# A change to a kernel

A Trainium2 kernel in Tile for eight cores. Each change is traced through the code before it is run; then its result is given, and at the end why.

## The inputs

From the reference program:

~~~python
D_MODEL = 1024
BATCH = 1
SEQ = 256
DEPTH = 1
N_META = 16
S5_GROUP = 16
S5_GROUPS = 32
S5_WIDTH = S5_GROUP * S5_GROUPS
S5_STATE = 64
DT_MIN = 0.001
DT_MAX = 0.1
HG_HEADS = 4
HG_HEAD_DIM = 128
HG_WIDTH = HG_HEADS * HG_HEAD_DIM
CHUNK = 64
N_BRANCH = 2
IN_WIDTH = S5_WIDTH + 4 * HG_WIDTH + N_BRANCH * D_MODEL
IN_SPLITS = (S5_WIDTH, S5_WIDTH + HG_WIDTH, S5_WIDTH + 2 * HG_WIDTH,
             S5_WIDTH + 3 * HG_WIDTH, S5_WIDTH + 4 * HG_WIDTH)
N_EXPERTS = 32
TOP_K = 4
D_EXPERT = D_MODEL
SWIGLU_ALPHA = 1.702
SWIGLU_LIMIT = 7.0
MOE_BLOCK = 256
EPS = 1e-6
kernel_name = "hybrid_s5_hgrn2_moe_meta"
~~~

The reference program's inputs, by name, type and shape, before any split over the cores:

~~~text
x: bfloat16 [1, 256, 1024]
meta_tokens: bfloat16 [16, 1024]
norm1_gain: bfloat16 [1, 1024]
w_in: bfloat16 [1, 1024, 4608]
s5_lambda_re: bfloat16 [1, 32, 64]
s5_lambda_im: bfloat16 [1, 32, 64]
s5_log_dt: bfloat16 [1, 32]
s5_b_re: bfloat16 [1, 32, 64, 16]
s5_b_im: bfloat16 [1, 32, 64, 16]
s5_c_re: bfloat16 [1, 32, 16, 64]
s5_c_im: bfloat16 [1, 32, 16, 64]
s5_d: bfloat16 [1, 32, 16]
s5_w_glu: bfloat16 [1, 512, 512]
hgrn_lb_logits: bfloat16 [2, 512]
hgrn_norm_gain: bfloat16 [1, 512]
w_branch_s5: bfloat16 [1, 512, 1024]
w_branch_hgrn: bfloat16 [1, 512, 1024]
w_out: bfloat16 [1, 1024, 1024]
norm2_gain: bfloat16 [1, 1024]
w_router: bfloat16 [1, 1024, 32]
b_router: bfloat16 [1, 32]
w_gate_up: bfloat16 [1, 32, 1024, 2048]
b_gate_up: bfloat16 [1, 32, 2048]
w_down: bfloat16 [1, 32, 1024, 1024]
b_down: bfloat16 [1, 32, 1024]
final_norm_gain: bfloat16 [1024]
~~~

## The kernel

This version passes the check below. Parts that the changes do not touch are left out, as marked.

~~~python
import contextlib
import math
import numpy as np
import concourse.bass as bass
from concourse import mybir
ALL = ("core_a", "core_b", "hbm")
F32 = mybir.dt.float32
BF16 = mybir.dt.bfloat16
I32 = mybir.dt.int32
U8 = mybir.dt.uint8
AF = mybir.ActivationFunctionType
OP = mybir.AluOpType
AX = mybir.AxisListType
CAP = 64
REST = 256 - CAP
RING1 = 11
RING2 = 4
T = 272
MAGIC = 12582912.0
TWO_PI = 6.2831845
SEGS = ((64, 0), (32, 512), (32, 768))
NSEG = len(SEGS)
GATHER = dict(repeat="R (q s) f -> S (R q) s f", sizes={"s": 8})
def input_shard_spec():
    return {
        "w_gate_up": (None, ALL, None, None),
        "w_down": (None, ALL, None, None),
        "b_gate_up": (None, ALL, None),
        "s5_lambda_re": (None, ALL, None),
        "s5_lambda_im": (None, ALL, None),
        "s5_log_dt": (None, ALL),
        "s5_b_re": (None, ALL, None, None),
        "s5_b_im": (None, ALL, None, None),
        "s5_c_re": (None, ALL, None, None),
        "s5_c_im": (None, ALL, None, None),
        "s5_d": (None, ALL, None),
        "s5_w_glu": (None, None, ALL),
        "w_branch_s5": (None, None, ALL),
        "w_branch_hgrn": (None, None, ALL),
        "w_out": (None, None, ALL),
        "hgrn_norm_gain": (None, ALL),
        "norm2_gain": (None, None),
        "w_router": (None, ALL, None),
    }
def _tables():
    p = np.arange(128)
    f = {}
    f["bmask"] = np.stack([(g == 2 * j + p // 64) for j in range(2) for g in range(4)], 1)
    f["cmaskC"] = np.stack([((p // 16) == 2 * j + g) for j in range(2) for g in range(2)], 1)
    f["cmask"] = np.stack([(p // 32 == c) for c in range(4)], 1)
    off, cols, o = {}, [], 0
    for k, v in f.items():
        off[k] = (o, o + v.shape[1])
        o += v.shape[1]
        cols.append(v.astype(np.float32))
    f32 = np.concatenate(cols, 1)
    return f32, off
def kernel(tc, ins, outs):
    nc = tc.nc
    out = outs[0]
    f32np, foff = _tables()
    t_f32 = nc.inline_tensor(f32np, name="tab_f32")
    V, S, G, PE, SP = nc.vector, nc.scalar, nc.gpsimd, nc.tensor, nc.sync
    def act(out, in_, func, **kw):
        return S.activation(out, in_, func, **kw)
    def tt(out, a, b, op, eng=None):
        return (eng or V).tensor_tensor(out=out, in0=a, in1=b, op=op)
    def ts(out, a, s1, s2, op0, op1=None, eng=None):
        if op1 is None:
            return (eng or V).tensor_scalar(out=out, in0=a, scalar1=s1, scalar2=None, op0=op0)
        return (eng or V).tensor_scalar(out=out, in0=a, scalar1=s1, scalar2=s2, op0=op0, op1=op1)
    def stt(out, a, s, b, op0, op1, **kw):
        return V.scalar_tensor_tensor(out=out, in0=a, scalar=s, in1=b, op0=op0, op1=op1, **kw)
    es = contextlib.ExitStack()
    with es:
        cp = es.enter_context(tc.sbuf_pool(name="const", bufs=1))
        wp = es.enter_context(tc.sbuf_pool(name="wts", bufs=RING1))
        pp = es.enter_context(tc.psum_pool(name="ps", bufs=8))
        def ct(shape, dt, name):
            return cp.tile(shape, dt, name=name)
        def ps(shape, name, dt=F32):
            return pp.tile(shape, dt, name=name, tag="ps")
        y1all = ct([64, 8, 256], BF16, "y1all")
        p2all = ct([128, 8, 256], BF16, "p2all")
        mall = ct([128, 8, 256], BF16, "mall")
        h1all = ct([128, 8, 256], BF16, "h1all")
        lgall = ct([128, 8, 66], F32, "lgall")
        rsall = [ct([128, 8, 2 * w], BF16, f"rsall{q}") for q, (w, _) in enumerate(SEGS)]
        h2all = [ct([128, 8 + 2 * (q == NSEG - 1), w + 2], F32, f"h2all{q}") for q, (w, _) in enumerate(SEGS)]
        exch = [y1all, p2all, mall, h1all, *rsall, *h2all, lgall]
        es.enter_context(tc.manual_schedule())
        cc = es.enter_context(
            tc.collective(
                replica_groups=[list(range(8))], shared_outs=[t[:] for t in exch], sems=5 + 2 * NSEG
            )
        )
        S.preload_act_table_set("exp_and_others")
        tcol = ct([128, T], F32, "tcol")
        G.iota(tcol[:], pattern=[[1, T]], base=0, channel_multiplier=0, allow_small_or_imprecise_dtypes=True)
        pcol = ct([128, 1], F32, "pcol")
        G.iota(pcol[:], pattern=[[0, 1]], base=0, channel_multiplier=1, allow_small_or_imprecise_dtypes=True)
        xr = ct([128, 2, 1024], BF16, "xr")
        xin = ins["x"][0].rearrange("(t p) c -> t p c", p=128)
        SP.dma_start(out=xr[:, 0], in_=xin[0])
        cf = ct([128, f32np.shape[1]], F32, "cf")
        SP.dma_start(out=xr[:, 1], in_=xin[1])
        wo = ct([128, 8, 128], BF16, "wo")
        SP.dma_start(out=wo[:], in_=ins["w_out"][0].rearrange("(p s) c -> p s c", s=8))
        gq = ct([20, 128], BF16, "gq")
        S.dma_start(out=gq[16:18], in_=ins["s5_lambda_re"][0].rearrange("(j g) p -> j (g p)", j=2))
        S.dma_start(out=gq[18:20], in_=ins["s5_lambda_im"][0].rearrange("(j g) p -> j (g p)", j=2))
        xm = ct([16, 1024], BF16, "xm")
        S.dma_start(out=xm[:], in_=ins["meta_tokens"][:, :])
        S.dma_start(out=gq[0:8], in_=ins["norm1_gain"][0].rearrange("(k p) -> k p", p=128))
        S.dma_start(out=gq[8:16], in_=ins["norm2_gain"][0].rearrange("(k p) -> k p", p=128))
        ldq = ct([2, 2], BF16, "ldq")
        G.dma_start(out=ldq[:], in_=ins["s5_log_dt"][0].rearrange("(j g) -> j g", j=2))
        wglu = ct([64, 8, 64], BF16, "wglu")
        G.dma_start(out=wglu[:], in_=ins["s5_w_glu"][0].rearrange("(p s) c -> p s c", s=8))
        G.dma_start(out=cf[:], in_=t_f32[:, :])
        pid = SP.partition_id()
        pidv = V.partition_id()
        hd = (pid // 2) * 128
        own = pid * 64
        oth = hd + 64 - (pid % 2) * 64
        def C(name):
            a, b = foff[name]
            return cf[:, a:b]
        esA = contextlib.ExitStack()
        sp = esA.enter_context(tc.sbuf_pool(name="work", bufs=1))
        def wt(shape, dt, name, tag=None):
            return sp.tile(shape, dt, name=name, tag=tag or name)
        wi = wt([128, 8, 768], BF16, "wi", tag="wi")
        win = ins["w_in"][0].rearrange("(k p) c -> p k c", p=128)
        segs = [
            (0, own, 64),
            (64, 2048 + own, 64),
            (256, 1024 + hd, 128),
            (128, 512 + hd, 128),
            (640, 1536 + oth, 64),
            (704, 1536 + own, 64),
            (384, 2560 + pid * 128, 128),
            (512, 3584 + pid * 128, 128),
        ]
        br = ct([128, 2, 16], BF16, "br")
        bi = ct([128, 2, 16], BF16, "bi")
        cr_ = ct([64, 64], BF16, "cr_")
        ci_ = ct([64, 64], BF16, "ci_")
        lbq = ct([2, 128], BF16, "lbq")
        for i, (c0, src, n) in enumerate(segs):
            SP.dma_start(out=wi[:, :, c0 : c0 + n], in_=win[:, :, bass.ds(src, n)])
            if i == 2:
                SP.dma_start(out=br[:], in_=ins["s5_b_re"][0].rearrange("(j g) p h -> (g p) j h", j=2))
                SP.dma_start(out=bi[:], in_=ins["s5_b_im"][0].rearrange("(j g) p h -> (g p) j h", j=2))
            if i == 4:
                SP.dma_start(out=cr_[:], in_=ins["s5_c_re"][0].rearrange("g h p -> (g h) p"))
                SP.dma_start(out=ci_[:], in_=ins["s5_c_im"][0].rearrange("g h p -> (g h) p"))
            if i == 2:
                SP.dma_start(out=lbq[:], in_=ins["hgrn_lb_logits"][:, bass.ds(hd, 128)])
        hown = ct([128, 2, 128], BF16, "hown")
        wb = ct([128, 8, 128], BF16, "wb")
        SP.dma_start(out=wb[0:64], in_=ins["w_branch_s5"][0].rearrange("(p s) c -> p s c", s=8))
        SP.dma_start(out=wb[64:128], in_=ins["w_branch_hgrn"][0].rearrange("(p s) c -> p s c", s=8))
        wr = ct([128, 32], BF16, "wr")
        g2o = ct([128, 1], BF16, "g2o")
        row = ct([1, 160], BF16, "row")
        gfbr = ct([128, 160], BF16, "gfbr")
        gfo, brt = gfbr[:, 0:128], gfbr[:, 128:160]
        bgu = ct([8, 4, 256], BF16, "bgu")
        bdn = ct([32, 128], BF16, "bdn")
        pidg = G.partition_id()
        def late_loads():
            G.dma_start(out=wr[:], in_=ins["w_router"][0])
            G.dma_start(out=row[:, 128:160], in_=ins["b_router"][0].rearrange("(o c) -> o c", o=1))
            G.dma_start(out=bgu[:], in_=ins["b_gate_up"][0].rearrange("e (j r) -> j e r", j=8))
            o = 0
            for w, c in SEGS:
                sl = bass.ds(pidg * w + c, w)
                G.dma_start(out=bdn[:, o : o + w], in_=ins["b_down"][0][:, sl])
                G.dma_start(out=row[:, o : o + w], in_=ins["final_norm_gain"][sl].rearrange("(o c) -> o c", o=1))
                o += w
        stream, slots = [], []
        def paced(dst, src):
            d = SP.dma_start(out=dst, in_=src)
            if len(stream) >= 4:
                tc.add_manual_dep(
                    d.ins,
                    stream[-4].ins.name,
                    mybir.DependencyInfo(mybir.DependencyClass.Sync, mybir.DependencyReason.DATA),
                    reason="pace",
                )
            stream.append(d)
        def load_slot(i, pool, tag):
            e, q = divmod(i, 6)
            w = pool.tile([128, 4096], BF16, name="w", tag=tag)
            if q < 4:
                v = w[:].rearrange("p (k c) -> p k c", k=2)
                for k in range(2):
                    r = 256 * q + 128 * k
                    for h in range(2):
                        c = slice(1024 * h, 1024 * h + 1024)
                        paced(v[:, k, c], ins["w_gate_up"][0, e, r : r + 128, c])
            elif e < 3:
                v = w[:].rearrange("p (j c) -> p j c", j=4)
                for j in range(4):
                    r = 512 * (q - 4) + 128 * j
                    paced(v[:, j, :], ins["w_down"][0, e, r : r + 128, :])
            else:
                v = w[:].rearrange("p (j c) -> p j c", j=8)
                src = ins["w_down"][0, e].rearrange("(j p) c -> p j c", p=128)
                if q == 4:
                    pieces = [(a, a + 2, 0, 512) for a in range(0, 8, 2)]
                else:
                    pieces = [(0, 4, 0, 256), (4, 8, 0, 256), (0, 4, 256, 512), (4, 6, 256, 512), (6, 8, 256, 512)]
                for a, b, c, d in pieces:
                    paced(v[:, a:b, c:d], src[:, a:b, 512 * (q - 4) + c : 512 * (q - 4) + d])
            slots.append(v)
        for i in range(RING1):
            load_slot(i, wp, "w")
        identb = ct([128, 128], BF16, "identb")
        ones = ct([128, 128], BF16, "ones")
        eps = ct([128, 1], F32, "eps")
        rmask = ct([128, T], F32, "rmask")
        warm = ct([128, 512], BF16, "warm")
        V.memset(ones[:], 1.0)
        V.memset(warm[:], 0.0)
        V.memset(eps[:], 1e-6)
        quarter = ct([128, 1], F32, "quarter")
        V.memset(quarter[:], 0.25)
        V.memset(rmask[:], 1.0)
        V.memset(rmask[:, 0:1], 0.0)
        V.memset(rmask[:, 16:272].rearrange("p (c l) -> p c l", l=32)[:, :, 0:1], 0.0)
        ssq = ct([128, 3], F32, "ssq")
        V.memset(ssq[:], 1.0)
        mhalf = ct([128, 3], F32, "mhalf")
        mone = ct([128, 3], F32, "mone")
        V.memset(mhalf[:], -0.5)
        V.memset(mone[:], -1.0)
        pm = ct([2, 1], BF16, "pm")
        ts(pm[:], pcol[0:2], -2.0, 1.0, OP.mult, OP.add)
        ts(identb[:], tcol[:, 0:128], pcol[:], None, OP.is_equal)
        def warm_at(tile_, n):
            w = tile_[:].rearrange("p a b -> p (a b)")
            for _ in range(n):
                PE.matmul(w, ones[:], warm[:], start=True, stop=True)
        def warm_pe(n):
            w_ps = ps([128, 512], "w_ps")
            for _ in range(n):
                PE.matmul(w_ps[:], ones[:], warm[:], start=True, stop=True)
        warm_pe(5)
        ldb = ct([2, 2, 64], BF16, "ldb")
        V.tensor_copy(out=ldb[:], in_=ldq[:].unsqueeze(2).to_broadcast([2, 2, 64]))
        gt_ps = ps([128, 22], "gt_ps", BF16)
        PE.transpose(gt_ps[:, 0:20], gq[:], identb[0:20, 0:20])
        PE.transpose(gt_ps[:, 20:22], ldb[:].rearrange("p g c -> p (g c)"), identb[0:2, 0:2])
        g12 = ct([128, 22], F32, "g12")
        warm_pe(7)
        lr, li, ldt = g12[:, 16:18], g12[:, 18:20], g12[:, 20:22]
        junk = wt([128, 1024], BF16, "junk", tag="x2b")
        junk2 = wt([128, 1024], BF16, "junk2", tag="x2a")
        s_ = {}
        def sm(name, n=2):
            s_[name] = wt([128, n], F32, "s5_" + name)
            return s_[name][:]
        dt, x_, th, e_, tx = sm("dt"), sm("x"), sm("th"), sm("e"), sm("tx")
        tu, nn, tri, trs = sm("tu"), sm("nn"), sm("tri", 6), sm("trs", 6)
        tur = tri[:, 0:2]
        sinw, cosw, shw = trs[:, 0:2], trs[:, 2:4], trs[:, 4:6]
        r1 = ct([128, 3], F32, "r1")
        act(junk[:], xr[:, 0], AF.Square, accum_out=ssq[:, 0:1])
        S.copy(out=g12[:], in_=gt_ps[:])
        act(dt, ldt, AF.Exp)
        act(junk[0:16], xm[:], AF.Square, accum_out=ssq[0:16, 2:3])
        stt(junk2[:], xr[:, 1], 1.0, xr[:, 1], OP.mult, OP.mult, accum_out=ssq[:, 1:2])
        m_, m2, rec, lrr, lii = sm("m"), sm("m2"), sm("rec"), sm("lrr"), sm("lii")
        lam_ops = [
# ... lines 277 to 312 left out
            act(ph[:, j, :], tcol[:], AF.Copy, scale=tur[:, j : j + 1])
            act(ph[:, 2 + j, :], tcol[:], AF.Identity, scale=tur[:, j : j + 1], bias=quarter[:])
        em1 = sm("em1")
        ts(em1, e_, 1.0, None, OP.add, eng=G)
        tt(em1, em1, tx, OP.mult, eng=G)
        rr = sm("rr")
        ts(rr, em1, 1.0, None, OP.add, eng=G)
        nr = sm("nr")
        tt(nr, em1, cosw, OP.mult, eng=G)
        sh2 = sm("sh2")
        tt(sh2, shw, shw, OP.mult, eng=G)
        ts(sh2, sh2, -2.0, None, OP.mult, eng=G)
        tt(nr, sh2, nr, OP.add, eng=G)
        ni = sm("ni")
        tt(ni, rr, sinw, OP.mult, eng=G)
        a1, a2, cre, cim = sm("a1"), sm("a2"), sm("cre"), sm("cim")
        a3, a4 = sm("a3"), sm("a4")
        tt(a1, nr, lrr, OP.mult, eng=G)
        tt(a2, ni, lii, OP.mult, eng=G)
        tt(a3, ni, lrr, OP.mult, eng=G)
        tt(a4, nr, lii, OP.mult, eng=G)
        tt(cre, a1, a2, OP.add, eng=G)
        tt(cim, a3, a4, OP.subtract, eng=G)
        bbr = wt([128, 2, 16], F32, "bbr")
        bbi = wt([128, 2, 16], F32, "bbi")
        tmpb = wt([128, 2, 16], F32, "tmpb")
        tmpc = wt([128, 2, 16], F32, "tmpc")
        def b16(a):
            return a.unsqueeze(2).to_broadcast([128, 2, 16])
        tt(tmpb[:], bi[:], b16(cim), OP.mult, eng=G)
        tt(bbr[:], br[:], b16(cre), OP.mult, eng=G)
        tt(bbr[:], bbr[:], tmpb[:], OP.subtract, eng=G)
        tt(tmpc[:], br[:], b16(cim), OP.mult, eng=G)
        tt(bbi[:], bi[:], b16(cre), OP.mult, eng=G)
        tt(bbi[:], bbi[:], tmpc[:], OP.add, eng=G)
        bd = wt([128, 2, 2, 64], BF16, "bd")
        bm = C("bmask").rearrange("p (j g) -> p j g", j=2)
        for j in range(2):
            for c, src in enumerate((bbr, bbi)):
                tt(
                    bd[:, j, c, :].rearrange("p (g h) -> p g h", g=4),
                    src[:, j, :].unsqueeze(1).to_broadcast([128, 4, 16]),
                    bm[:, j, :].unsqueeze(2).to_broadcast([128, 4, 16]),
                    OP.mult,
                    eng=G,
                )
        dsk = ct([64, 1], BF16, "dsk")
        G.dma_start(out=dsk[:], in_=ins["s5_d"][0].rearrange("g (h o) -> (g h) o", o=1))
        hgain = ct([128, 1], BF16, "hgain")
        G.dma_start(out=hgain[64:128, :], in_=ins["hgrn_norm_gain"][0].rearrange("(c o) -> c o", o=1))
        cx = wt([64, 2, 4, 64], BF16, "cx")
        for c, src in enumerate((cr_, ci_)):
            tt(
                cx[:, c],
                src[:].unsqueeze(1).to_broadcast([64, 4, 64]),
                C("cmaskC")[0:64].unsqueeze(2).to_broadcast([64, 4, 64]),
                OP.mult,
                eng=G,
            )
        asb = wt([128, 2, 128], BF16, "asb")
        G.memset(asb[:], 0.0)
        xg = wt([128, 8, T], BF16, "xg")
        tps = [ps([128, 2, T], "tp", BF16) for _ in range(4)]
        for i, (n, lo) in enumerate(((128, 16), (128, 144), (16, 0))):
            for k in range(8):
                src = xn[:, i, 128 * k : 128 * k + 128] if n == 128 else xnm[:, 128 * k : 128 * k + 128]
                PE.transpose(tps[k // 2][:, k % 2, lo : lo + n], src, identb[0:n, 0:n])
        for k in range(4):
            act(xg[:, k], tps[k // 2][:, k % 2], AF.Copy, scale=g12[:, k : k + 1])
        for k in (4, 6):
            tt(
                xg[:, k : k + 2], tps[k // 2][:],
                g12[:, k : k + 2].unsqueeze(2).to_broadcast([128, 2, T]), OP.mult,
            )
        ts(pn[:], ph[:], MAGIC, MAGIC, OP.add, OP.subtract)
        tt(ph[:], ph[:], pn[:], OP.subtract)
        def proj(c0, m, lo, name, p=None, ks=range(8)):
            p = p if p is not None else ps([m, T - lo], name)[:]
            for k in ks:
                PE.matmul(p, wi[:, k, c0 : c0 + m], xg[:, k, lo:T], start=(k == 0), stop=(k == 7))
            return p
        uo = proj(0, 128, 0, "uo")
        uT = wt([64, T], BF16, "uT")
        S.copy(out=uT[:], in_=uo[0:64, :])
        tab = wt([128, 4, T], F32, "tab")
        act(tab[:], ph[:], AF.Sin, scale=TWO_PI)
        S.preload_act_table_set("exp_and_others")
        tabb = wt([128, 4, 256], BF16, "tabb")
        lbt = ct([128, 5], F32, "lbt")
        bt_ps = ps([64, 4, 128], "bt_ps", BF16)
        for j in range(2):
            for c in range(2):
                PE.transpose(bt_ps[:, 2 * j + c, :], bd[:, j, c, :], identb[:])
        bt = wt([64, 4, 128], BF16, "bt")
        V.tensor_copy(out=bt[:], in_=bt_ps[:])
        f_ps = proj(256, 128, 0, "f_ps", ks=range(2))
        bu = []
        for i in range(4):
            b = ps([128, T], "bu")
            PE.matmul(b[:], bt[:, i, :], uT[:], start=True, stop=True)
            bu.append(b)
        lb_ps = ps([128, 1], "lb_ps")
        PE.matmul(lb_ps[:], lbq[:], pm[:], start=True, stop=True)
        act(lbt[:, 1:2], lb_ps[:], AF.Tanh, scale=0.5)
        proj(256, 128, 0, "f_ps", f_ps, range(2, 8))
        W = [wt([128, 4, T], F32, "W0", tag="bigA"), wt([128, 4, T], F32, "W1", tag="bigB")]
        for j in range(2):
            cj, sj = tab[:, 2 + j, :], tab[:, j, :]
            tt(W[j][:, 0], bu[2 * j][:], cj, OP.mult)
            tt(W[j][:, 1], bu[2 * j + 1][:], sj, OP.mult)
            tt(W[j][:, 0], W[j][:, 0], W[j][:, 1], OP.add, eng=G)
            tt(W[j][:, 2], bu[2 * j + 1][:], cj, OP.mult)
            tt(W[j][:, 3], bu[2 * j][:], sj, OP.mult)
            tt(W[j][:, 2], W[j][:, 2], W[j][:, 3], OP.subtract, eng=G)
        G.tensor_copy(out=tabb[:], in_=tab[:, :, 16:])
        thf = wt([128, T], F32, "thf")
        act(thf[:], f_ps, AF.Tanh, scale=0.5)
        tho = wt([128, 256], F32, "tho")
        act(tho[64:128], uo[64:128, 16:], AF.Tanh, scale=0.5)
        sgo = wt([128, 256], F32, "sgo")
        q_ps = proj(128, 128, 16, "q_ps")
        qT = wt([128, 256], F32, "qT")
        thq = wt([128, 256], F32, "thq")
        act(thq[:], q_ps, AF.Tanh, scale=0.5)
        ts(lbt[:, 2:3], lbt[:, 1:2], -0.25, 0.25, OP.mult, OP.add)
        ts(lbt[:, 3:4], lbt[:, 2:3], -1.0, 1.0, OP.mult, OP.add)
        ts(lbt[:, 4:5], lbt[:, 2:3], -1.0, None, OP.mult)
        fT = wt([128, T], F32, "fT")[:]
        kT = wt([128, T], F32, "kT")[:]
        ts(fT, thf[:], lbt[:, 2:3], lbt[:, 3:4], OP.mult, OP.add)
        ts(kT, thf[:], lbt[:, 4:5], lbt[:, 2:3], OP.mult, OP.add, eng=G)
        stt(sgo[64:128], tho[64:128], 1.0, uo[64:128, 16:], OP.add, OP.mult)
        stt(qT[:], thq[:], 1.0, q_ps, OP.add, OP.mult)
        zz = [wt([128, 2, T], BF16, "zz0"), wt([128, 2, T], BF16, "zz1")]
        for j in range(2):
            rb = rr[:, j : j + 1].to_broadcast([128, T])
            for c in range(2):
                V.tensor_tensor_scan(
                    out=zz[j][:, c], data0=rb, data1=W[j][:, 2 * c], initial=0.0, op0=OP.mult, op1=OP.add
                )
        v_ps = ps([128, 3, 128], "v_ps")
        for i, (n, lo) in enumerate(((128, 16), (128, 144), (16, 0))):
            for k in range(8):
                PE.matmul(
                    v_ps[0:n, i, :], xg[:, k, lo : lo + n], wi[:, k, 640:768],
                    start=(k == 0), stop=(k == 7),
                )
        vn = wt([128, 3, 128], BF16, "vn")
        S.copy(out=vn[:, 0:2], in_=v_ps[:, 0:2])
        S.copy(out=vn[0:16, 2], in_=v_ps[0:16, 2])
        g_ps = ps([128, 2, 256], "g_ps")
        for i in range(2):
            proj(384 + 128 * i, 128, 16, "g", g_ps[:, i, :])
        ct_ps = ps([128, 4, 64], "ct_ps", BF16)
        for c in range(2):
            for j in range(2):
                PE.transpose(
                    ct_ps[:, 2 * c + j, :],
                    cx[:, c, 2 * j : 2 * j + 2, :].rearrange("p a b -> p (a b)"),
                    identb[0:64, 0:64],
                )
        ctr = wt([128, 2, 64], BF16, "ctr")
        nct = wt([128, 4, 64], BF16, "nct")
        S.copy(out=ctr[:], in_=ct_ps[:, 0:2, :])
        S.mul(nct[:], ct_ps[:], -1.0)
        gth = wt([128, 2, 256], F32, "gth")
        act(gth[:], g_ps[:], AF.Tanh, scale=0.5)
        hgt = wt([128, 9, T], F32, "hgt", tag="wi")
        lf, bT, e1, e2, exq, exk, exb, ro = (hgt[:, i, :] for i in range(8))
        S.preload_act_table_set("natural_log_exp_and_others")
        act(lf, fT, AF.Ln)
        late_loads()
        pr = [wt([128, 4, 256], BF16, "pr0"), wt([128, 4, 256], BF16, "pr1")]
        y_ps = ps([64, 256], "y_ps")
        n = 0
        for j in range(2):
            cj, sj = tabb[:, 2 + j, :], tabb[:, j, :]
            zr, zi = zz[j][:, 0, 16:], zz[j][:, 1, 16:]
            tt(pr[j][:, 0], zr, cj, OP.mult)
            tt(pr[j][:, 1], zi, sj, OP.mult)
            tt(pr[j][:, 2], zr, sj, OP.mult)
            tt(pr[j][:, 3], zi, cj, OP.mult)
            for q, w in enumerate((ctr[:, j], nct[:, j], nct[:, 2 + j], nct[:, 2 + j])):
                PE.matmul(y_ps[:], w, pr[j][:, q, :], start=(n == 0), stop=(n == 7))
                n += 1
        xo_ps = ps([128, 2, 128], "xo_ps", BF16)
        G.tensor_copy(out=hown[:], in_=xr[:, :, bass.ds(pidg * 128, 128)])
        for t in range(2):
            PE.transpose(xo_ps[:, t, :], hown[:, t, :], identb[:])
        xoT = ct([128, 256], BF16, "xoT")
        S.copy(out=xoT[:].rearrange("p (t c) -> p t c", t=2), in_=xo_ps[:])
        wrf = ct([128, 32], F32, "wrf")
        V.tensor_copy(out=g2o[:], in_=g12[:, bass.ds(pidv + 8, 1)])
        tt(wrf[:], wr[:], g2o[:].to_broadcast([128, 32]), OP.mult)
        usb = ct([128, 128], BF16, "usb")
        ts(usb[:], tcol[:, 0:128], pcol[:], None, OP.is_gt)
        am = ct([128, 4, 32], U8, "am")
        stt(
            am[:], tcol[:, 0:128].rearrange("p (c l) -> p c l", c=4), pcol[:],
            C("cmask").unsqueeze(2).to_broadcast([128, 4, 32]), OP.is_ge, OP.mult,
        )
        bone = ct([8, 8, CAP], BF16, "bone")
        V.tensor_copy(out=bone[:], in_=identb[0:8, 0:8].unsqueeze(2).to_broadcast([8, 8, CAP]))
        warm_pe(16)
        vb = wt([128, 2, 4, 128], BF16, "vb", tag="x4")
        for t in range(2):
            tt(
                vb[:, t],
                vn[:, t, :].unsqueeze(1).to_broadcast([128, 4, 128]),
                C("cmask").unsqueeze(2).to_broadcast([128, 4, 128]),
                OP.mult,
                eng=G,
            )
        V.tensor_tensor_scan(out=bT, data0=rmask[:], data1=lf, initial=0.0, op0=OP.mult, op1=OP.add)
        b3 = bT[:, 16:].rearrange("p (c l) -> p c l", l=32)
        e13 = e1[:, 0:256].rearrange("p (c l) -> p c l", l=32)
        tt(e13, b3, b3[:, :, 15:16].to_broadcast([128, 8, 32]), OP.subtract)
        ts(e1[:, 0:256], e1[:, 0:256], 80.0, -80.0, OP.min, OP.max)
        tt(
            e2[:, 16:].rearrange("p (c l) -> p c l", l=32),
            b3[:, :, 31:32].to_broadcast([128, 8, 32]), b3, OP.subtract, eng=G,
        )
        tt(e2[:, 0:16], bT[:, 15:16].to_broadcast([128, 16]), bT[:, 0:16], OP.subtract, eng=G)
        act(exq[:, 0:256], e1[:, 0:256], AF.Exp)
        act(exk[:, 0:256], e1[:, 0:256], AF.Exp, scale=-1.0)
        yf = wt([64, 256], F32, "yf")
        yc = wt([64, 256], F32, "yc")
        y3 = wt([64, 256], F32, "y3")
        stt(yf[:], uT[:, 16:], dsk[:], y_ps[:], OP.mult, OP.add)
        ts(yc[:], yf[:], -7.4, None, OP.max)
        tt(y3[:], yc[:], yc[:], OP.mult)
        ts(y3[:], y3[:], 0.044715, 1.0, OP.mult, OP.add)
        tt(y3[:], y3[:], yc[:], OP.mult)
        act(y3[:], y3[:], AF.Exp, scale=-2.0 * math.sqrt(2.0 / math.pi))
        act(y3[:], y3[:], AF.Ln, bias=1.0)
        act(y3[:], y3[:], AF.Exp, scale=-1.0)
        act(e2, e2, AF.Exp)
        act(exb[:, 0:256], bT[:, 16:], AF.Exp)
        qd = wt([128, 256], BF16, "qd")
        kd = wt([128, 256], BF16, "kd")
        qi = wt([128, 256], BF16, "qi")
        ko = wt([128, T], BF16, "ko")
        tt(qd[:], qT[:], exq[:, 0:256], OP.mult)
        tt(kd[:], kT[:, 16:], exk[:, 0:256], OP.mult)
        p1 = wt([64, 256], BF16, "p1")
        tt(p1[:], yf[:], y3[:], OP.mult)
        tt(ko[:], kT, e2, OP.mult)
        cc.remote_dma_broadcast_einops(y1all[:], p1[:], remote_sem=cc.sems[0], **GATHER)
        cc.wait_inc(cc.sems[0], 16, acquire=[y1all[:]])
        tt(qi[:], qT[:], exb[:, 0:256], OP.mult, eng=G)
        a_ps = ps([128, 2, 128], "a_ps")
        for t in range(2):
            sl = slice(128 * t, 128 * t + 128)
            PE.matmul(a_ps[:, t], kd[:, sl], qd[:, sl], start=True, stop=True)
        kot_ps = ps([128, 3, 128], "kot_ps", BF16)
        PE.transpose(kot_ps[:, 0, :], ko[:, 16:144], identb[:])
        PE.transpose(kot_ps[:, 1, :], ko[:, 144:272], identb[:])
        PE.transpose(kot_ps[0:16, 2, :], ko[:, 0:16], identb[:])
        kot = wt([128, 3, 128], BF16, "kot")
        S.copy(out=kot[0:16, 2, :], in_=kot_ps[0:16, 2, :])
        S.copy(out=kot[:, 0:2, :], in_=kot_ps[:, 0:2, :])
        for t in range(2):
            V.copy_predicated(out=asb[:, t, :], mask=am[:].rearrange("p c l -> p (c l)"), data=a_ps[:, t])
        kvm = ps([128, 128], "kvm")
        PE.matmul(kvm[:], kot[0:16, 2, :], vn[0:16, 2, :], start=True, stop=True)
        kvs = []
        for t in range(2):
            kv = ps([128, 4, 128], "kv")
            PE.matmul(
                kv[:].rearrange("p c e -> p (c e)"), kot[:, t, :],
                vb[:, t].rearrange("p c e -> p (c e)"), start=True, stop=True,
            )
            kvs.append(kv)
        st = wt([128, 8, 128], F32, "st", tag="bigA")
        sb = wt([128, 8, 128], BF16, "sb", tag="x2b")
        V.tensor_copy(out=st[:, 0], in_=kvm[:])
        exb3 = exb[:, 0:256].rearrange("p (c l) -> p c l", l=32)
        o_ps = ps([128, 256], "o_ps")
        for t in range(2):
            PE.matmul(
                o_ps[:, 128 * t : 128 * t + 128], vn[:, t, :], asb[:, t, :],
                start=(t == 0), stop=False, skip_group_check=True,
            )
        z_ps = ps([64, 256], "z_ps")
        zc = wt([64, 256], F32, "zc")
        def step(c):
            stt(st[:, c + 1], st[:, c], exb3[:, c, 31:32], kvs[c // 4][:, c % 4], OP.mult, OP.add)
        def inter(c):
            S.copy(out=sb[:, c], in_=st[:, c] if c else kvm[:])
            PE.matmul(
                o_ps[:, 32 * c : 32 * c + 32], sb[:, c], qi[:, 32 * c : 32 * c + 32],
                start=False, stop=(c == 7), skip_group_check=True,
            )
        for c in range(5):
            step(c)
            warm_pe(1)
            inter(c)
        for r in range(8):
            PE.matmul(z_ps[:], wglu[:, r, :], y1all[:, r, :], start=(r == 0), stop=(r == 7))
        for c in range(5, 8):
            if c < 7:
# ... lines 614 to 631 left out
        for h in (slice(0, 64), slice(64, 128)):
            cc.remote_dma_broadcast_einops(p2all[h], p2[h], remote_sem=cc.sems[1], **GATHER)
        cc.wait_inc(cc.sems[1], 32, acquire=[p2all[:]])
        warm_pe(12)
        bs_ps = ps([128, 256], "bs_ps")
        bh_ps = ps([128, 256], "bh_ps")
        for r in range(8):
            PE.matmul(bs_ps[:], wb[0:64, r, :], p2all[0:64, r, :], start=(r == 0), stop=(r == 7))
        for r in range(8):
            PE.matmul(bh_ps[:], wb[64:128, r, :], p2all[64:128, r, :], start=(r == 0), stop=(r == 7))
        mg = wt([128, 256], BF16, "mg")
        stt(gth[:, 0], gth[:, 0], 1.0, bs_ps[:], OP.add, OP.mult)
        stt(gth[:, 1], gth[:, 1], 1.0, bh_ps[:], OP.add, OP.mult)
        tt(mg[:], gth[:, 0], gth[:, 1], OP.add)
        cc.remote_dma_broadcast_einops(mall[:], mg[:], remote_sem=cc.sems[2], **GATHER)
        cc.wait_inc(cc.sems[2], 16, acquire=[mall[:]])
        esA.close()
        sp = es.enter_context(tc.sbuf_pool(name="work2", bufs=1, reuse_waits="tile"))
# ... lines 650 to 656 left out
        for r in range(8):
            PE.matmul(dt_ps[:], wo[:, r, :], mall[:, r, :], start=(r == 0), stop=(r == 7))
        h1T = wt([128, 256], F32, "h1T")
        stt(h1T[:], dt_ps[:], 0.5, xoT[:], OP.mult, OP.add)
# ... lines 661 to 668 left out
        for t in range(2):
            for r in range(8):
                PE.matmul(
                    dh_ps[:, t, :], mall[:, r, 128 * t : 128 * t + 128], wo[:, r, :],
                    start=(r == 0), stop=(r == 7),
                )
        lgm = wt([128, 66], F32, "lgm")
        V.tensor_copy(out=lgm[:], in_=lg_ps[:].rearrange("p t c -> p (t c)"))
        cc.remote_dma_broadcast_einops(lgall[:], lgm[:], remote_sem=cc.sems[4], repeat="R p f -> S p R f")
        h1o = wt([128, 256], BF16, "h1o")
        stt(
            h1o[:], dh_ps[:].rearrange("p t c -> p (t c)"), 0.5,
            hown[:].rearrange("p t c -> p (t c)"), OP.mult, OP.add,
        )
        cc.remote_dma_broadcast_einops(h1all[:], h1o[:], remote_sem=cc.sems[3], repeat="R p f -> S p R f")
        cc.wait_inc(cc.sems[4], 16, acquire=[lgall[:]])
        cc.wait_inc(cc.sems[3], 16, acquire=[h1all[:]])
        bg_ps = ps([128, 3, 2, 8], "bg_ps", BF16)
        for e in range(3):
# ... lines 688 to 699 left out
        V.tensor_reduce(
            out=lgs[:].rearrange("p t c -> p (t c)"),
            in_=lgall[:].rearrange("p r x -> p x r"),
            axis=AX.X, op=OP.add,
        )
# ... lines 705 to 744 left out
        xe = wt([128, 8, 4, CAP], BF16, "xe")
        h13 = h1all[:].rearrange("p r (t c) -> p r t c", t=2)
        for k in range(8):
            x_ps = ps([128, 4 * CAP], "x_ps")
            for t in range(2):
                rhs = sel[:, t].rearrange("p e c -> p (e c)")
                PE.matmul(x_ps[:], h13[:, k, t, :], rhs, start=(t == 0), stop=(t == 1))
            dst = xe[:, k].rearrange("p e c -> p (e c)")
            if k % 2:
                act(dst, x_ps[:], AF.Copy, scale=g12[:, 8 + k : 9 + k])
            else:
                ts(dst, x_ps[:], g12[:, 8 + k : 9 + k], None, OP.mult)
        ct_ps2 = ps([128, 4], "ct_ps2")
        for t in range(2):
# ... lines 759 to 776 left out
        for q, (w, c) in enumerate(SEGS):
            b = 128 // w
            hv = h1all[:, c // 128 : (c + 8 * w) // 128].rearrange("p k (t b c) -> p k t b c", t=2, b=b)
            for t in range(2):
                V.tensor_copy(
# ... lines 782 to 806 left out
        def bias_terms():
            bt_ps2 = ps([128, 2, 128], "bt_ps2")
            for t in range(2):
                PE.matmul(bt_ps2[:, t, :], wlT[:, t, :], bdn[:], start=True, stop=True)
            for q, (w, _) in enumerate(SEGS):
                o = (0, 64, 96)[q]
                V.tensor_copy(out=h1s[q][:, 1], in_=bt_ps2[:, :, o : o + w])
        def gate_up(e, middle):
# ... lines 815 to 818 left out
            for k in range(8):
# ... lines 820 to 822 left out
                for j in range(8):
                    for q, dst in enumerate((g, u)):
                        PE.matmul(
                            dst[:, j, :], w[:, q, 128 * j : 128 * j + 128], xe[:, k, e, :],
                            start=(k == 0 and j == 0), stop=(k == 7), skip_group_check=True,
                        )
            ga = sp.tile([128, 8, CAP], F32, name="ga")
            up = sp.tile([128, 8, CAP], F32, name="up")
            th_ = sp.tile([128, 8, CAP], F32, name="th_")
            hd_ = sp.tile([128, 8, CAP], BF16, name="hd_", bufs=2)
            tmps.append((ga, up, th_))
            for q, (dst, src) in enumerate(((ga, g), (up, u))):
                b = bgT[:, e, q, :].unsqueeze(2).to_broadcast([128, 8, CAP])
                tt(dst[:], src[:], b, OP.add)
                if q == 0:
                    ts(ga[:], ga[:], 7.0, None, OP.min)
# ... lines 839 to 843 left out
        def gate_up_last(middle):
# ... lines 845 to 867 left out
            ga = sp.tile([128, 8, CAP], F32, name="ga")
            up = sp.tile([128, 8, CAP], F32, name="up")
            th_ = sp.tile([128, 8, CAP], F32, name="th_")
            hd_ = sp.tile([128, 8, CAP], BF16, name="hd_", bufs=2)
# ... lines 872 to 887 left out
        def overflow(fb, cpt, tmp):
            groups = [(a, min(128, REST - a)) for a in range(0, REST, 128)]
            def flat(tile_, n):
                return tile_[:].rearrange("p a b c -> p (a b c)")[:, 0:n]
            s0 = flat(selw, 2 * REST).rearrange("p (t c) -> p t c", t=2)
            sl2 = flat(sel, 2 * REST).rearrange("p (t c) -> p t c", t=2)
            cw2 = flat(sel0, 512).rearrange("p (q t c) -> p q t c", q=2, t=2)
            xe2 = p2all[:, :, 0:REST]
            hd2 = wt([128, 8, REST], BF16, "hd2")
            ga2, up2, th2 = (x[:].rearrange("p a b -> p (a b)")[:, 0:REST] for x in tmp)
            ye2 = wt([128, 2, 256], BF16, "ye2")
            wq = mall[:]
            rke = wt([128, 2, 2], F32, "rke")
            hk = wt([128, 256], BF16, "hk")
# ... lines 902 to 904 left out
            with tc.For_i(0, 4, 1) as e:
# ... lines 906 to 917 left out
                with tc.For_i(0, 8, 1) as k:
                    xp = fb[:, 0:REST]
                    V.tensor_copy(out=hk[:].unsqueeze(1), in_=h1all[:, bass.ds(k, 1), :])
                    V.tensor_copy(out=gk[:], in_=g12[:, bass.ds(k + 8, 1)])
                    for t in range(2):
                        PE.matmul(xp, hk[:, 128 * t : 128 * t + 128], sl2[:, t], start=(t == 0), stop=(t == 1))
                    ts(xe2[:, bass.ds(k, 1), :], xp.unsqueeze(1), gk[:], None, OP.mult)
                with tc.For_i(0, 8, 1) as j:
# ... lines 926 to 932 left out
                    gu2 = [fb[:, 0:REST], fb[:, REST : 2 * REST]]
                    for q, dst in enumerate(gu2):
                        for k in range(8):
                            w = wq[:, k, :].rearrange("p (c two) -> p two c", two=2)[:, q, :]
                            PE.matmul(dst, w, xe2[:, k, :], start=(k == 0), stop=False)
                        PE.matmul(
                            dst,
                            bge[:].rearrange("p (r two) -> p two r", two=2)[:, q, :],
                            bj[:],
# ... lines 942 to 967 left out
        class Down:
            def __init__(self, e, hd_):
                self.e, self.hd, self.tmp = e, hd_, tmps[-1]
            def mm(self):
                yT = self.yT = ps([128, 8, CAP], "yT")
                for j in range(8):
                    w = slots[6 * self.e + 4 + j // 4][:, j % 4, :]
                    for m in range(8):
                        PE.matmul(
                            yT[:, m, :], w[:, 128 * m : 128 * m + 128], self.hd[:, j, :],
                            start=(j == 0 and m == 0), stop=(j == 7), skip_group_check=True,
                        )
                self.ys = sp.tile([128, 8, CAP], BF16, name="ys")
                V.tensor_copy(out=self.ys[:, 0:4], in_=yT[:, 0:4])
                S.copy(out=self.ys[:, 4:8], in_=yT[:, 4:8])
            def tr(self):
                lo = CAP * (self.e % 2)
                ty = self.ty = ps([128, 8, 128], "ty", BF16)
                for m in range(8):
                    PE.transpose(ty[lo : lo + CAP, m, :], self.ys[:, m, :], identb[:])
                yv = yes[self.e // 2][lo : lo + CAP].rearrange("p (m c) -> p m c", m=8)
                V.tensor_copy(out=yv[:, 0:4], in_=ty[lo : lo + CAP, 0:4])
                S.copy(out=yv[:, 4:8], in_=ty[lo : lo + CAP, 4:8])
        def acc(q, t):
            return accs[(q, t)][:]
        def combine(pair, ye, q, first, last):
            w, c = SEGS[q]
            for t in range(2):
                if first:
                    accs[(q, t)] = ps([128, 8 * w], "acc")
                PE.matmul(
                    acc(q, t), cw[:, pair, t, :], ye[:, c : c + 8 * w],
                    start=first, stop=last, skip_group_check=True,
                )
# ... lines 1002 to 1015 left out
            def weights(q, js):
                for j in js:
                    for m in range(ms[q]):
                        PE.matmul(
                            yT[q][:, m, :], slots[22 + q][:, j, 128 * m : 128 * m + 128], hd_[:, j, :],
                            start=(j == 0 and m == 0), stop=(j == 7), skip_group_check=True,
                        )
            def turn(q):
                for m in range(ms[q]):
                    PE.transpose(ty[q][CAP:128, m, :], ys[q][:, m, :], identb[:])
                o = 512 * q
                yv = ye[CAP:128, o : o + 128 * ms[q]].rearrange("p (m c) -> p m c", m=ms[q])
                S.copy(out=yv, in_=ty[q][CAP:128, 0 : ms[q]])
            def tokens(js):
                for j in js:
                    PE.matmul(
                        yc[CAP:128, :], hd_[:, j, :], slots[23][:, j, 256:512], start=(j == 0), stop=(j == 7)
                    )
# ... lines 1034 to 1048 left out
        def send_part(q):
            w, _ = SEGS[q]
            part = wt([128, 8, 2, w], BF16, f"part{q}", tag=("ga", "th_", "up")[q])
            for t in range(2):
                src = acc(q, t).rearrange("p (s c) -> p s c", s=8)
                (V.tensor_copy if t == (q < 2) else S.copy)(out=part[:, :, t, :], in_=src)
            cc.remote_dma_broadcast_einops(
                rsall[q][:], part[:].rearrange("p s t c -> p s (t c)"),
                remote_sem=cc.sems[5 + q], rearrange="R p S f -> S p R f",
            )
        D = [Down(0, gate_up(0, {}))]
# ... lines 1060 to 1066 left out
        D.append(Down(3, gate_up(3, {4: D[2].mm, 6: D[2].tr})))
        for q in range(NSEG):
            combine(0, yes[0], q, True, False)
        S.preload_act_table_set("natural_log_exp_and_others")
# ... lines 1071 to 1074 left out
        def red(q, t):
            return r_ps[q][:, t, :] if q == 1 else r_ps[q][t][:]
        def partials(q):
            w = SEGS[q][0]
            cc.wait_inc(cc.sems[5 + q], 16, acquire=[rsall[q][:]])
            terms = [h1s[q][:, i].rearrange("p t c -> p (t c)") for i in range(2)]
            terms += [rsall[q][:, c, :] for c in range(8)]
            if q == 1:
                dsts = [(r_ps[q][:].rearrange("p t c -> p (t c)"), 0, 2 * w)]
            else:
                dsts = [(red(q, t), w * t, w) for t in range(2)]
            for dst, o, n in dsts:
                for i in range(10):
                    PE.matmul(
                        dst, identb[:], terms[i][:, o : o + n], start=(i == 0), stop=(i == 9),
                    )
        def message(q):
# ... lines 1092 to 1100 left out
            if q == 1:
                tt(hv, r_ps[q][:], g.unsqueeze(1).to_broadcast([128, 2, w]), OP.mult)
            cc.remote_dma_broadcast_einops(
                h2all[q][:, 0:8], ms2[q][:], remote_sem=cc.sems[5 + NSEG + q], repeat="R p f -> S p R f"
            )
        partials(0)
# ... lines 1107 to 1113 left out
        for q, (w, _) in enumerate(SEGS):
            cc.wait_inc(cc.sems[5 + NSEG + q], 16, acquire=[h2all[q][:, 0:8]])
            w2 = SEGS[2][0]
            dst = h2all[2][:, 8 + q, w2 : w2 + 2] if q < 2 else ss3[:]
            V.tensor_reduce(
                out=dst, in_=h2all[q][:, :, w : w + 2].rearrange("p r x -> p x r"), axis=AX.X, op=OP.add
            )
        act(r3[:], ss3[:], AF.Ln, scale=1.0 / 1024, bias=eps[:])
        act(r3[:], r3[:], AF.Exp, scale=-0.5)
        ot = wt([128, 2, 1024], BF16, "ot", tag="ex")
        for t in range(2):
            for q in (0, 2, 1):
                w, c = SEGS[q]
                dst = ot[:, t, c : c + 8 * w].rearrange("p (r c) -> p r c", r=8)
                src = h2all[q][:, 0:8, 0:w].bitcast(BF16)[:, :, w * t : w * t + w]
                if q == 1:
                    act(dst, src, AF.Copy, scale=r3[:, t : t + 1])
                else:
                    ts(dst, src, r3[:, t : t + 1], None, OP.mult)
                if q != 2:
                    sl = slice(512 * q, 512 * q + 512)
                    SP.dma_start(out=out[0, 128 * t : 128 * t + 128, sl], in_=ot[:, t, sl])
~~~

## The check

Each version is built for the chip and then run in the instruction-level simulator with its race detector on. The run must end, and the outputs must be finite and agree with the reference within bounds. A version can fail by a data race, a semaphore race, a deadlock, NaN or inf, wrong values, a read of memory that it has not written, or a refusal by the build. The simulator fills memory that was never written with NaN and refuses most reads of bytes that still belong to an earlier tile. Tile gives a tile its slot at its first write; tiles of one tag take their slots in the order in which the code first writes them, while other ready work may be reordered; a deadlock over slots is found when the kernel is built.

## Change 1, to the kernel above

~~~diff
--- before.py
+++ after.py
@@ -2,6 +2,7 @@
 import math
 import numpy as np
 import concourse.bass as bass
+from concourse.libnrt import PhysicalAddress, get_dma_mask_from_physical, logical_to_physical_core_id
 from concourse import mybir
 ALL = ("core_a", "core_b", "hbm")
 F32 = mybir.dt.float32
@@ -87,11 +88,12 @@
         lgall = ct([128, 8, 66], F32, "lgall")
         rsall = [ct([128, 8, 2 * w], BF16, f"rsall{q}") for q, (w, _) in enumerate(SEGS)]
         h2all = [ct([128, 8 + 2 * (q == NSEG - 1), w + 2], F32, f"h2all{q}") for q, (w, _) in enumerate(SEGS)]
-        exch = [y1all, p2all, mall, h1all, *rsall, *h2all, lgall]
+        vx = ct([128, 3, 128], BF16, "vx")
+        exch = [vx, y1all, p2all, mall, h1all, *rsall, *h2all, lgall]
         es.enter_context(tc.manual_schedule())
         cc = es.enter_context(
             tc.collective(
-                replica_groups=[list(range(8))], shared_outs=[t[:] for t in exch], sems=5 + 2 * NSEG
+                replica_groups=[list(range(8))], shared_outs=[t[:] for t in exch], sems=6 + 2 * NSEG
             )
         )
         S.preload_act_table_set("exp_and_others")
@@ -123,6 +125,14 @@
         hd = (pid // 2) * 128
         own = pid * 64
         oth = hd + 64 - (pid % 2) * 64
+        def swap(dst, src, sem):
+            for arm in tc.SwitchCoreId([mybir.EngineType.Pool], n=128):
+                peer = PhysicalAddress.from_phys(logical_to_physical_core_id(arm.logical ^ 1))
+                cc.remote_dma(
+                    dst, src, remote_sem=cc.sems[sem], pid=peer.pnc, routing_id=peer.rid,
+                    dma_engine_mask=get_dma_mask_from_physical(arm.pa.phys, peer.phys),
+                )
+            cc.wait_inc(cc.sems[sem], 16, acquire=[dst])
         def C(name):
             a, b = foff[name]
             return cf[:, a:b]
@@ -460,6 +470,7 @@
         vn = wt([128, 3, 128], BF16, "vn")
         S.copy(out=vn[:, 0:2], in_=v_ps[:, 0:2])
         S.copy(out=vn[0:16, 2], in_=v_ps[0:16, 2])
+        swap(vx[:, 0:2].rearrange("p a b -> p (a b)"), vn[:, 0:2].rearrange("p a b -> p (a b)"), 11)
         g_ps = ps([128, 2, 256], "g_ps")
         for i in range(2):
             proj(384 + 128 * i, 128, 16, "g", g_ps[:, i, :])
~~~

### Trace

1. Hunks in order.
 - Import: adds `PhysicalAddress`, `get_dma_mask_from_physical`, `logical_to_physical_core_id`.
 - Buffers: adds `vx = ct([128, 3, 128], BF16, "vx")` in pool "const", 3*128*2 = 768 bytes per partition. It goes first in `exch`, and so in `shared_outs`. `sems` goes from 5+6 = 11 to 6+6 = 12.
 - Helper `swap`: a switch over core ids on the Pool engine, one `cc.remote_dma` per arm to `arm.logical ^ 1`, then `cc.wait_inc(cc.sems[sem], 16, acquire=[dst])`.
 - Call: after the two `vn` copies, `swap(vx[:, 0:2]..., vn[:, 0:2]..., 11)`. It reads `vn` and writes the peer's `vx`. No PSUM tile is added.

2. Does index 11 collide with another semaphore of `cc`? The fixed uses are `cc.sems[0]` to `cc.sems[4]`. `cc.sems[5 + q]` gives 5, 6, 7 for q = 0, 1, 2. `cc.sems[5 + NSEG + q]` gives 8, 9, 10. Index 11 is the twelfth semaphore, exactly what `6 + 2 * NSEG` allots. No other printed line names it, and `swap` is called once, so one message per core meets one wait.

3. Is the expected count of 16 consistent with the message? The existing broadcasts wait for 16 with eight senders, which is 2 per sender; `p2all` sends two halves and waits for 32, which is 2*8*2. The new message has one sender and waits for 16. The Trainium skill's page on DMA states that a transfer's full completion is 16, with participating engines each posting and the remainder being made up on the hardware path; on the Pool path all 16 post. A point-to-point transfer contributing 16 fits that rule. What `dma_engine_mask` does to the count is not stated there. If a mask restricted the engines without making up the remainder, the wait would hang; no printed line shows that. This stays open as a residual risk.

4. Are the pairs symmetric? For logical core 0 the arm computes 1, and for core 1 it computes 0. For core 4 it gives 5, and for core 7 it gives 6. The map is an involution over 0..7, so every core receives exactly one message and none leaves the group of eight. The switch with n=128 covers larger ids, but only the arm of the running core executes. The peer's physical id and routing id come from the same `peer` object, and the mask from both physical ids.

5. Can the two cores of a pair wait on each other for ever? The send needs `vn`, written by `S.copy(out=vn[:, 0:2], in_=v_ps[:, 0:2])`, which needs `v_ps`, `xg` and `wi`. None of these depends on a remote message: the first existing remote wait is `cc.wait_inc(cc.sems[0], 16, acquire=[y1all[:]])`, much later. Within `swap` the send is written before the wait. Both cores therefore reach the send with no cross-core condition except buffer readiness, announced through `shared_outs`. The cycle does not form.

6. Does the Pool queue lose something when it stops here? Pool work before the call includes `kT`, the `W` combinations and `tabb`. After it come `late_loads()`, the `hown` copy and `vb`. The peer's send needs none of the Pool work after its own call. Even with the wait on Pool, these operations are only delayed.

7. Are the shapes legal? `vx[:, 0:2].rearrange("p a b -> p (a b)")` is [128, 256] BF16, contiguous 512 bytes per partition. The source view of `vn` has the same shape and dtype. Both are SBUF, so the rule that DMA cannot touch PSUM is met; no cast and no accumulate is asked. Partitions come from dim 0 alone on both sides.

8. Does the DMA read all of `vn` as written data? `S.copy` writes `vn[:, 0:2]` on 128 partitions from `v_ps[0:128, 0]` and `v_ps[0:128, 1]`, both filled by the n = 128 trips. The third block is written on only 16 partitions, but the swap does not send it. No unwritten byte is read.

9. Who reads `vx`? No printed line after the call reads it; the matmuls into `o_ps` still use `vn[:, t, :]`, and `vb` is built from `vn`. `vx[:, 2]` is neither written nor read. `oth`, the column loads and the 128-wide V projection all stay. Values flowing to the outputs are thus unchanged, including on a wrong peer.

10. Is anything racing with the arriving write? `vx` has its own const slot, `bufs=1`, never reused, with no local writer. The remote write is its only access apart from the acquire and its listing in `shared_outs`.

11. Does a later tile overwrite `vn` while the DMA is still reading it? `vn` lives in pool "work", which closes at `esA.close()`. Pool "work2" uses `reuse_waits="tile"`, so new tiles wait on the accessors of the old ones. The own wait on semaphore 11 reports the arriving message, not the departing one, so the closure rests on the tracked send. `p1`, `p2` and `mg` lie in that pool as send sources too, but a broadcast is not the same call. In addition the peer's wait on 11 stands in the code before its `p1`, `p2` and `mg` sends, and `mall` is awaited before the pool closes. This gap is narrow.

12. Is a crossbar transpose in flight beside the remote write, the hang that the Trainium skill describes in its page on hangs? The printed transposes are `PE.transpose`, on the tensor engine; no DMA transpose appears.

13. Is there space? The growth is 768 bytes in the const pool. A total cannot be formed because tiles of "work" and "work2" are among the left-out lines. Small growth makes refusal unlikely but not excluded.

14. Left-out lines (in combine_setup, down_last, gate_up, gate_up_last, message, overflow and elsewhere) cannot be checked for a use of index 11 or `vx`; the diff alters none of them.

15. Weighing: no fault follows from a printed line. The riskiest new access is the pairwise remote write into `vx`, closed by its own slot in `shared_outs`, its own semaphore 11 and the send-before-wait order. Residual risks are the masked engine count against 16 (hang) and space (refusal). The forecast is that the version passes, with outputs unchanged.

Verdict before the run: it passes the check (chance of passing: 68 in 100).

### Result

The version passed the check.

## Why change 1 passed

A near version read memory that it had not written, or went out of bounds:

~~~text
concourse.bass_interp.WorkerFailure: Worker process crashed during simulation: 3 (exit code 1), 5 (exit code 1), 8 (exit code 1)
Worker 3 raised RuntimeError: Attempt to read data for sbuf tensor vn_534 (id: 122) accessed memory that's partially uninitialized
(The other workers' errors are in this exception's `raised`, and on stderr.)
~~~

From that version to this one:

~~~diff
--- before.py
+++ after.py
@@ -471,5 +471,5 @@
         S.copy(out=vn[:, 0:2], in_=v_ps[:, 0:2])
         S.copy(out=vn[0:16, 2], in_=v_ps[0:16, 2])
-        swap(vx[:].rearrange("p a b -> p (a b)"), vn[:].rearrange("p a b -> p (a b)"), 11)
+        swap(vx[:, 0:2].rearrange("p a b -> p (a b)"), vn[:, 0:2].rearrange("p a b -> p (a b)"), 11)
         g_ps = ps([128, 2, 256], "g_ps")
         for i in range(2):
~~~

The place where it could most easily have broken is the source of the new send. `vn` is a [128, 3, 128] tile, but its third block is written on 16 partitions only: `S.copy(out=vn[0:16, 2], in_=v_ps[0:16, 2])`. The first two blocks are written on all 128 by `S.copy(out=vn[:, 0:2], in_=v_ps[:, 0:2])`, and those are all that `swap(vx[:, 0:2]..., vn[:, 0:2]..., 11)` sends.

The near version sent `vn[:]`, so it also read partitions 16 to 127 of block 2: 112 partitions of 256 bytes that nothing had written. Its message names that tile: "Attempt to read data for sbuf tensor vn_534 (id: 122) accessed memory that's partially uninitialized". The only line that differs is the `swap` call, so the slice `[:, 0:2]` is what prevents the error. The deciding rule is the checker's: the bytes that a `cc.remote_dma` sends from an SBUF tile must all have been written.

The rest holds because semaphore 11 is new and gains one message per core, and because `cc.wait_inc` only declares the coming 16 and holds no engine. No printed line reads `vx`, so outputs are unchanged; the announced count is still waited for at the kernel's end. The pass shows that the masked send met that count.

On a chip. No chip run of this version is shown, and a pass in the simulator leaves that open.

The trace in hindsight. Step 8 decided it: "The third block is written on only 16 partitions, but the swap does not send it."

Step 6 supposes a wait that stops Pool ("Does the Pool queue lose something when it stops here?"). By default `cc.wait_inc` executes nothing and holds no engine; later accesses of `vx` on this core would wait. Step 11's "the peer's wait on 11 stands in the code before" its later sends therefore orders none of them, and its reuse argument must rest on the tracked send alone. For the same reason the send-before-wait order that steps 5 and 15 cite does no work here, since no engine stops at that wait; their conclusions stand without it.

Step 14 marked left-out lines without relying on them. The result settles, for the simulator, the doubts of steps 3 and 13: the count of 16 was met with the mask, and the 768 added bytes fitted.

To carry over. When a change sends a whole tile to another core, check that every partition of every block of the source was written; a block filled on only some partitions must be filled on the rest first, or its unwritten partitions must stay outside the slice sent.
